# A change to a kernel

A Trainium2 kernel in raw Bass. Each change is traced through the code before it is run; then its result is given, and at the end why.

## The inputs

From the reference program:

~~~python
D_MODEL = 1024
BATCH = 1
SEQ = 256
DEPTH = 1
N_MEM = 256
D_MIX = D_MODEL
D_MLSTM = D_MIX // 2
N_MLSTM_HEADS = 4
MLSTM_HEAD_DIM = D_MLSTM // N_MLSTM_HEADS
MLSTM_CHUNK = 128
CONV_WIDTH = 5
D_GMLP = D_MIX - D_MLSTM
N_GMLP_GROUPS = 4
GMLP_GROUP_DIM = D_GMLP // N_GMLP_GROUPS
GMLP_CHUNK = 128
N_GATES = 4 * N_MLSTM_HEADS
PROJ_COLS = 4 * D_MLSTM + N_GATES + 2 * D_GMLP
N_XATTN_HEADS = 4
XATTN_HEAD_DIM = D_MODEL // N_XATTN_HEADS
N_EXPERT_GROUPS = 4
EXPERTS_PER_GROUP = 8
N_EXPERTS = N_EXPERT_GROUPS * EXPERTS_PER_GROUP
TOP_K_IN_GROUP = 2
D_EXPERT = D_MODEL // 2
MOE_BLOCK = 128
RMS_EPS = 1e-6
LN_EPS = 1e-5
NEG_INIT = -1e30
DEPTH_2 = 2
N_BRANCHES = 3
NORM_EPS = 1e-6
D_HYENA = 512
HYENA_EMB_DIM = 33
HYENA_FILTER_ORDER = 64
HYENA_FAST_DECAY_PCT = 0.3
HYENA_SLOW_DECAY_PCT = 1.5
HYENA_DECAY_TARGET = 1e-2
GLA_HEADS = 4
GLA_KEY_DIM = 512
GLA_VALUE_DIM = 512
GLA_HEAD_K = GLA_KEY_DIM // GLA_HEADS
GLA_HEAD_V = GLA_VALUE_DIM // GLA_HEADS
GLA_CHUNK = 64
def setup_inputs(seed=0):
    out = dict(first_inputs(seed))
    for name, value in second_inputs(seed + 1).items():
        if name != "x":
            out[name + "_2"] = value
    return out
def setup_inputs(seed=0):
    import zlib
    import numpy as np
    out = dict(_drawn_inputs(seed))
    spreads = {}
    factors = {'conv_b': 4.993, 'b_rg': 8.0, 'ln_v_b': 5.698}
    for name, (base, spread) in spreads.items():
        noise = np.random.default_rng([zlib.crc32(name.encode()), seed]).standard_normal(out[name].shape)
        drawn = base * np.exp(spread * noise) if base else spread * noise
        out[name] = jnp.asarray(drawn.astype(out[name].dtype))
    for name, factor in factors.items():
        out[name] = (out[name] * factor).astype(out[name].dtype)
    return out
~~~

## The kernel

This version passes the check below. Parts that the changes do not touch are left out, as marked.

~~~python
import concourse.bass as bass
from concourse import mybir
import contextlib
import numpy as np
F32 = mybir.dt.float32
F32R = mybir.dt.float32r
BF16 = mybir.dt.bfloat16
I32 = mybir.dt.int32
ALU = mybir.AluOpType
ACT = mybir.ActivationFunctionType
AX = mybir.AxisListType
T = 256
# ... lines 13 to 16 left out
U_MOE = 33
GROUPS = 16
UNITS_PER_GROUP = 12
U_B2 = U_MOE + GROUPS * UNITS_PER_GROUP
# ... lines 21 to 27 left out
N_UNITS = U_B2 + (2 * L_CHUNKS + 1) // 2
# ... lines 29 to 110 left out
    def up(self, *event):
        self.n += self.step
        if event:
            assert self.at.setdefault(event, self.n) == self.n, (self.sem.name, event)
        return self.sem, self.step
    def __getitem__(self, event):
        event = event if isinstance(event, tuple) else (event,)
        return self.sem, self.at[event] if self.known else self.at.get(event, 0)
    @property
    def now(self):
        return self.sem, self.n
class Port:
    def __init__(self, engine=None):
        self.engine, self.met, self.chunk = engine, {}, 0
    def wait_ge(self, sem, value):
        if self.met.get(sem.name, 0) < value:
            self.met[sem.name] = value
            if self.engine:
                self.engine.wait_ge(sem, value)
    def then_inc(self, sem, step):
        return self
    def matmul(self, *a, **k):
        return self.engine.matmul(*a, **k) if self.engine else self
    def transpose(self, *a):
        return self.engine.transpose(*a) if self.engine else self
    def activation(self, *a, **k):
        return self.engine.activation(*a, **k) if self.engine else self
    def preload_act_table_set(self, name):
        return self.engine.preload_act_table_set(name) if self.engine else self
    def tensor_tensor(self, *a):
        return self.engine.tensor_tensor(*a) if self.engine else self
    def tensor_scalar(self, *a):
        return self.engine.tensor_scalar(*a) if self.engine else self
    def scalar_tensor_tensor(self, *a):
        return self.engine.scalar_tensor_tensor(*a) if self.engine else self
    def tensor_copy(self, *a):
        return self.engine.tensor_copy(*a) if self.engine else self
    def tensor_reduce(self, *a):
        return self.engine.tensor_reduce(*a) if self.engine else self
    def tensor_tensor_scan(self, *a):
        return self.engine.tensor_tensor_scan(*a) if self.engine else self
    def tensor_tensor_reduce(self, *a):
        return self.engine.tensor_tensor_reduce(*a) if self.engine else self
    def bn_stats(self, *a):
        return self.engine.bn_stats(*a) if self.engine else self
    def bn_aggr(self, *a):
        return self.engine.bn_aggr(*a) if self.engine else self
    def reciprocal(self, *a):
        return self.engine.reciprocal(*a) if self.engine else self
    def memset(self, *a):
        return self.engine.memset(*a) if self.engine else self
    def dma_start(self, *a):
        return self.engine.dma_start(*a) if self.engine else self
    def watch(self, count):
        if self.engine:
            self.count = self.engine.value_load(count, min_val=0, max_val=512)
            self.seen = self.engine.mark_branch_hint_location()
    @contextlib.contextmanager
    def overflow(self, most):
        met = dict(self.met)
        if self.engine is None:
            yield
        else:
            name = str(self.engine.engine).split(".")[-1]
            self.engine.br_cond(self.count < most + 1, f"fits_{name}", f"over_{name}").branch_hint(self.seen)
            with self.engine.bass.body(f"over_{name}", valid_engines=[self.engine.engine]):
                yield
                self.engine.br(f"fits_{name}")
            self.engine.bass.switch_bb(f"fits_{name}")
        self.met = met
BASE = 16896
R = 7
NH = 6
LAHEAD = 4
CAP = 64
B2 = 2 * U_B2
MAGIC = 1.5 * 2.0 ** 23
C1, C2 = 6.28125, float(np.float32(2 * np.pi - 6.28125))
C3 = float(np.float32(2 * np.pi - 6.28125 - np.float64(np.float32(C2))))
PI_LO = float(np.nextafter(np.float32(np.pi), np.float32(0)))
SC = 128 ** -0.5
XS = 256 ** -0.5
CON_WIDTH = {"iota": 64, "onehot": 512, "cf": 130, "cb": 130, "m2": 64, "edge": 64, "lrone": 1}
LOW_ON_POOL = {1, 3} | {B2 + l * L_CHUNKS + L_AT[n] + i for l, n, i in
                        ((0, "v", 0), (0, "v", 3), (0, "g", 0), (0, "g", 2),
# ... lines 196 to 204 stand in the diff
    home = {u: u % R for u in range(U_MOE)}
    home.update(FIRST_HOMES)
    follow, u = {}, max(FIRST_HOMES) + 1
    for v in range(U_MOE, U_B2):
        slot = home[v]
        if u < LAST_UNIT.get(slot, N_UNITS):
            home[u] = slot
            follow[v] = u
            u += 1
    assert u == U_B2 + R
    for u in range(u, N_UNITS):
        home[u] = home[u - R]
    return home, follow
class Region:
    def __init__(self, nc, start, end):
        self.nc, self.o, self.end = nc, start, end
    def __call__(self, name, shape, dt=F32, keep=True):
        n = 2 if dt == BF16 else 4
        for w in shape[1:]:
            n *= w
        t = self.nc.alloc_sbuf_tensor_at(name, shape, dt, offset=self.o)
        if keep:
            self.o += (n + 31) // 32 * 32
        assert self.o <= self.end, (name, self.o, self.end)
        return t
class Memory:
    def __init__(self, nc):
        def at(name, shape, off, dt=F32):
            return nc.alloc_sbuf_tensor_at(name, shape, dt, offset=off)
        fix = Region(nc, BASE, 229344)
        self.X = fix("X", [128, 2, 1024])
        HA_AT = fix.o
        self.HA = fix("HA", [128, 8, 256], F32R)
        LA_AT = fix.o
        self.LA = fix("LA", [128, 8, 256], F32R)
        HB_AT = fix.o
        self.HB = fix("HB", [128, 8, 256], F32R)
        LB_AT = fix.o
        self.LB = fix("LB", [128, 8, 256], F32R)
        WH_AT = fix.o
        self.WH = fix("WH", [128, NH, 1024], F32R)
        self.PARS = fix("PARS", [128, N_PAR])
        CONS_AT = fix.o
        self.CONS = fix("CONS", [128, N_CON])
        self.SM = fix("SM", [128, 240])
        self.CNT = fix("CNT", [128, 8], I32)
        self.JNK = fix("JNK", [128, 2, 512], BF16)
        self.DIAG = fix("DIAG", [128, 2, 128])
        self.RING = fix("RING", [128, R, 2048], keep=False)
        self.RINGL = fix("RINGL", [128, R, 2048], F32R)
        Z, ZEND = fix.o, fix.end
        self.P = [nc.alloc_psum_tensor(f"P{i}", [128, 512], F32) for i in range(8)]
        z = Region(nc, Z, ZEND)
        self.KT = z("KT", [128, 8, 256])
        self.MEM = z("MEM", [128, 2, 1024], keep=False)
        self.VN = z("VN", [128, 2, 1024])
        self.IG = z("IG", [4, 2, 256])
        self.FG = z("FG", [4, 2, 256])
        self.RT1 = z("RT1", [4, 2, 256])
        self.NC = z("NC", [128, 2, 256])
        self.SI = z("SI", [4, 2, 128])
        self.KWR = z("KWR", [4, 2, 128])
        self.ONEROW = z("ONEROW", [4, 128])
        self.QP = z("QP", [128, 2, 260])
        self.QK = z("QK", [128, 8, 256])
        self.V1 = z("V1", [128, 2, 4, 130])
        self.SO = z("SO", [128, 2, 512])
        self.GV = z("GV", [128, 2, 512], keep=False)
        self.HS = z("HS", [128, 2, 512])
        self.GU = z("GU", [128, 4, 256])
        self.LNG = z("LNG", [128, 512])
        self.LNB = z("LNB", [128, 512])
        self.BS = z("BS", [128, 4, 128])
        self.WST = z("WST", [128, 4, 128])
        self.COLS = z("COLS", [128, 12, 4])
        self.MN = z("MN", [128, 2, 512])
        self.KW = z("KW", [128, 2, 2, 128])
        self.CA = z("CA", [128, 2, 2, 130])
        self.T1 = z("T1", [128, 2, 130])
        self.DN = z("DN", [128, 4])
        self.QX = at("QX", [128, 4, 256], Z + 16384)
        self.PX = at("PX", [128, 2, 2, 256], Z + 28672)
        self.PTX = at("PTX", [128, 2, 256], Z + 32768)
        K1_AT = ZEND - 8192
        WF_AT = Z + 34816
        WR_AT = WF_AT + 16384
        assert WR_AT + 8192 <= K1_AT - 8192
        z = Region(nc, Z, K1_AT - 8192)
        XT_AT = z.o
        self.XT = z("XT", [128, 2, 8, 256])
        self.ST = z("ST", [128, 2, 2, 256], F32R)
        GS_AT = z.o
        self.GS = z("GS", [128, 512])
        self.HT = z("HT", [128, 4, 128])
        self.YSH = z("YSH", [128, 1024], F32R)
        self.SS = z("SS", [128, 2, 256], F32R)
        self.SW = z("SW", [128, 2, 256])
        self.RS = z("RS", [128, 7, 64])
        self.MB = z("MB", [128, 2, 32], BF16)
        self.YSL = at("YSL", [128, 1024], CONS_AT + 4 * CON["le"], F32R)
        assert CON["le"] + 1024 <= CON["iota"]
        assert z.o <= WF_AT
        z.o = WF_AT
        self.GF2 = z("GF2", [128, 1024], keep=False)
        self.HF = z("HF", [128, 2, 2, 512])
        self.HBI = z("HBI", [1, 512])
        self.XTMP = z("XTMP", [128, 512])
# ... lines 312 to 319 stand in the diff
        self.WR = zr("WR", [128, 8, 36])
        self.WRH = zr("WRH", [128, 8, 36], F32R)
        self.WRL = zr("WRL", [128, 8, 36], F32R)
        self.LGT = zr("LGT", [36, 256])
        self.LG = zr("LG", [128, 2, 36])
        self.BRB = zr("BRB", [128, 36])
        self.BRD = zr("BRD", [36, 36])
        self.LTB = zr("LTB", [128, 128], BF16)
        self.ONB = zr("ONB", [128, 128], BF16)
        self.RXH = at("RXH", [128, 4, 256], Z + 16384, F32R)
        self.RXL = at("RXL", [128, 4, 256], Z + 28672, F32R)
        self.XN = at("XN", [128, 1024], Z + 28672)
        self.RUH = at("RUH", [128, 4, 256], Z, F32R)
        self.RUL = at("RUL", [128, 4, 256], Z + 4096, F32R)
        self.RT = at("RT", [128, 5, 64], Z + 16384)
        self.NHI = at("NHI", [128, 2, 1024], HB_AT, F32R)
        self.NLO = at("NLO", [128, 2, 1024], LB_AT, F32R)
        self.XN2 = at("XN2", [128, 2, 1024], WF_AT + 4096)
        self.H32 = at("H32", [128, 8, 256], XT_AT)
        self.WF = at("WF", [128, 4, 1024], WF_AT + 4096)
        assert WF_AT + 4096 + 16384 <= K1_AT - 8192
        self.GF = at("GF", [128, 2, 512], GS_AT)
        self.HTF = at("HTF", [128, 4, 256], GS_AT + 4096)
        self.K0W = at("K0W", [128, 2, 2, 512], HA_AT)
        self.K0 = at("K0", [128, 2, 2, 512], HB_AT)
        z = Region(nc, LA_AT, LA_AT + 8192)
        self.TF = z("TF", [128, 2, 2, 256])
        self.DEC = z("DEC", [128, 2, 512])
        self.K1 = at("K1", [128, 2, 2, 512], K1_AT)
        b2 = Region(nc, Z, K1_AT)
        self.MG = b2("MG", [128, 2, 1024])
        self.GSB = b2("GSB", [128, 2, 512])
        self.X0 = b2("X0", [128, 4, 256])
        self.ZV = b2("ZV", [128, 4, 256])
        self.QPC = b2("QPC", [128, 2, 260])
        self.CVT = b2("CVT", [128, 2, 256])
        QT_AT = b2.o
        self.QT = b2("QT", [128, 4, 256])
        KT_AT = b2.o
        self.KTT = b2("KTT", [128, 4, 256])
        VV_AT = b2.o
        self.VV = b2("VV", [128, 2, 512])
        LAB_AT = b2.o
        self.LAB = b2("LAB", [128, 2, 2, 512])
        QE_AT = b2.o
        self.QE = b2("QE", [128, 2, 2, 130])
        self.KE = b2("KE", [128, 2, 2, 128])
        self.QE2 = b2("QE2", [128, 2, 2, 130])
        self.KE2 = b2("KE2", [128, 2, 2, 128])
        OO_AT = b2.o
        self.GO = b2("OO", [128, 2, 512])
        SM_AT = b2.o
        self.QI = b2("QI", [128, 2, 128])
        self.ATT = b2("ATT", [128, 2, 128])
        self.AT2 = b2("AT2", [128, 2, 64])
        self.PW = b2("PW", [128, 4, 128], keep=False)
        self.KN = b2("KN", [128, 2, 128])
        self.UU = b2("UU", [128, 2, 128])
        self.W2A = b2("W2A", [128, 512])
        self.LRT = b2("LRT", [128, 256])
        self.CVT4 = at("CVT4", [128, 8, 128], LAB_AT)
        self.SGT = at("SGT", [128, 2, 512], KT_AT)
        self.PXP = at("PXP", [128, 4, 272], QE_AT)
        self.PSA = at("PSA", [128, 7, 272], LAB_AT)
        self.PH = at("PH", [128, 4, 256], LB_AT, F32R)
        self.PL = at("PL", [128, 4, 256], LB_AT + 4096, F32R)
        self.GH = at("GH", [128, 4, 256], LAB_AT, F32R)
        self.GL = at("GL", [128, 4, 256], LAB_AT + 4096, F32R)
        self.ZVN = at("ZVN", [128, 2, 512], KT_AT)
        self.TMP = at("TMP", [128, 2, 512], VV_AT)
        self.TAB = at("TAB", [128, 4, 2, 256], QE_AT)
        self.YY = at("YY", [128, 2, 2, 512], SM_AT)
        assert SM_AT + 8192 <= K1_AT
        self.HH = at("HH", [128, 4, 256], OO_AT, F32R)
        self.HL = at("HL", [128, 4, 256], QT_AT, F32R)
        self.GB = at("GB", [128, 1024], LAB_AT)
        self.YB = at("YB", [128, 2, 1024], Z)
        self.FH = at("FH", [128, 4, 256], HB_AT, F32R)
        self.FL = at("FL", [128, 4, 256], HB_AT + 4096, F32R)
        self.GEL = at("GEL", [128, 2, 256], QT_AT)
# ... lines 400 to 407 left out
        for name, off in (("ek1", K1_AT), ("ef2", WF_AT + 8192), ("ef1", WF_AT), ("ewr", WR_AT), ("egs", Z + 20480),
                          ("ez", K1_AT - 8192), ("ext", Z + 8192), ("eha", HA_AT), ("ela", LA_AT), ("ew0", WH_AT),
                          ("ew1", WH_AT + 8192), ("ew2", WH_AT + 16384)):
# ... lines 411 to 450 left out
class Signals:
    def __init__(self, nc):
# ... lines 453 to 457 left out
        self.unit = signal("unit")
        self.turned = signal("turned")
        self.turn = signal("turn")
        self.product = signal("product")
# ... lines 462 to 498 left out
        self.hw1_in, self.hw2_in, self.hw3_in = (signal(n, 16) for n in ("hw1_in", "hw2_in", "hw3_in"))
# ... lines 500 to 508 left out
def hi_half(e, m, s, c):
# ... lines 510 to 512 left out
    elif c >= B2:
        slot = f"ew{(c - B2) // 2}"
        e.wait_ge(*s.unit[max(u for u in range(U_MOE, U_B2) if m.home[u] == slot)])
# ... lines 516 to 561 left out
def rstd_diagonal(e, m, s, tag, t, before=None):
# ... lines 563 to 1340 left out
def sync_attend(e, m, s, A):
# ... lines 1342 to 1346 left out
    for u in range(30, U_MOE):
# ... lines 1348 to 1716 left out
    e.wait_ge(*s.square["moe", 1, 1])
    rstd_mean(e, m, s, "moe", 1)
    for q in range(4):
        vector_route_upper(e, m, s, 1, q)
    rstd_end(e, m, s, "moe", 1)
    vector_scale(e, m, s, "moe", 1)
    e.wait_ge(*s.norm_hi["moe", 0])
    e.scalar_tensor_tensor(m.NLO[:, 0, :], m.X[:, 0, :], m.SM[:, 12:13], plain(m.NHI[:, 0, :]), ALU.mult,
                           ALU.subtract).then_inc(*s.norm_lo.up("moe", 0))
    e.wait_ge(*s.turn["logits"])
    e.wait_ge(*s.scale["moe", 1])
    e.wait_ge(*s.drain["bias"])
    for t in range(2):
        e.scalar_tensor_tensor(m.LG[:, t, :], m.P[1][:, t * 36:(t + 1) * 36], m.SM[:, 12 + t:13 + t], m.BRB[:, :], ALU.mult,
                               ALU.add).then_inc(*s.drain.up("logits", t))
    groups, experts = m.LG[:, :, 0:4], m.LG[:, :, 4:36].rearrange("p t (g e) -> p t g e", g=4)
    gm, gx = route_row(m, 0, 2), route_row(m, 0, 4)[:, 2:4]
    max1, max2, ohg, tmg, tm = (route_small(m, 4, 8 * i, 8) for i in range(5))
    eix = route_row(m, 4, 48)[:, 40:48]
    all4 = (128, 2, 4, 8)
    g8, g4, g32 = (lambda i: route_8(m, i)), (lambda i: route_4(m, i)), (lambda i: route_32(m, i))
    e.wait_ge(*s.drain["logits", 1])
    max_of(e, s, groups, gm, "group")
    max_of(e, s, experts, max1, "first")
    not_max(e, s, groups, gm, tm, "group")
    not_max(e, s, experts, max1, g4(NE), "first")
    numbered(e, m, s, tm, "group")
    numbered(e, m, s, g8(NE), "first")
    first_of(e, s, tm, gx, "group")
    first_of(e, s, g8(NE), eix, "first")
    one_hot(e, m, s, tm, gx, ohg, "group")
    one_hot(e, m, s, g8(NE), eix, g8(OH1), "first")
    e.tensor_tensor(tmg, groups, spread(gm, 128, 2, 4), ALU.subtract).then_inc(*s.vec.up("group gaps"))
    e.wait_ge(*s.vec["hot", "first"])
    e.scalar_tensor_tensor(g32(5), g32(OH1), -3e38, m.LG[:, :, 4:36], ALU.mult, ALU.add).then_inc(*s.vec.up("others"))
    e.tensor_tensor(g4(ONE), spread(ohg, *all4), g4(OH1), ALU.mult).then_inc(*s.vec.up("one"))
    second = max2.rearrange("p t g -> p (t g)")
    e.wait_ge(*s.vec["others"])
    max_of(e, s, g8(5), second, "second")
    not_max(e, s, g8(5), second, g8(NE), "second")
    numbered(e, m, s, g8(NE), "second")
    first_of(e, s, g8(NE), eix, "second")
    one_hot(e, m, s, g8(NE), eix, g8(OH2), "second")
    e.wait_ge(*s.vec["hot", "second"])
    e.tensor_tensor(g4(TWO), spread(ohg, *all4), g4(OH2), ALU.mult).then_inc(*s.vec.up("two"))
    e.wait_ge(*s.vec["two"])
    e.tensor_tensor(m.MB[:, :, :], g32(ONE), g32(TWO), ALU.add).then_inc(*s.vec.up("chosen"))
    e.wait_ge(*s.vec["chosen"])
    e.tensor_scalar(g32(1), m.MB[:, :, :], 1000.0, -1000.0, ALU.mult, ALU.add).then_inc(*s.vec.up("not chosen"))
    e.wait_ge(*s.product["places"])
    e.wait_ge(*s.vec["not chosen"])
    e.tensor_tensor(g32(1), m.P[1][:, 128:192].rearrange("p (t c) -> p t c", t=2), g32(1), ALU.add).then_inc(*s.vec.up("places"))
def vector_route_weights(e, m, s):
    max1, max2, ohg, tmg, tm = (route_small(m, 4, 8 * i, 8) for i in range(5))
    pt, qd, w1, w2 = (route_row(m, 3, 2 * i + 2)[:, 2 * i:2 * i + 2] for i in range(4))
    one, two, weights = route_32(m, ONE), route_32(m, TWO), route_32(m, 5)
    e.tensor_tensor(tm, max2, max1, ALU.subtract).then_inc(*s.vec.up("gaps"))
    e.wait_ge(*s.vec["gaps"])
    e.tensor_tensor(tm, tm, ohg, ALU.mult).then_inc(*s.vec.up("its gap"))
    e.wait_ge(*s.vec["its gap"])
    e.tensor_reduce(qd, tm, AX.X, ALU.add).then_inc(*s.vec.up("expert gap"))
    e.wait_ge(*s.func["group exp"])
    e.tensor_reduce(pt, tmg, AX.X, ALU.add).then_inc(*s.vec.up("group sum"))
    e.wait_ge(*s.vec["group sum"])
    e.reciprocal(pt, pt).then_inc(*s.vec.up("group weight"))
    e.wait_ge(*s.func["expert exp"])
    e.tensor_scalar(w1, qd, 1.0, None, ALU.add).then_inc(*s.vec.up("w1 under"))
    e.wait_ge(*s.vec["w1 under"])
    e.reciprocal(w1, w1).then_inc(*s.vec.up("w1 over"))
    e.wait_ge(*s.vec["w1 over"])
    e.tensor_tensor(w1, w1, pt, ALU.mult).then_inc(*s.vec.up("w1"))
    e.wait_ge(*s.vec["w1"])
    e.tensor_tensor(w2, w1, qd, ALU.mult).then_inc(*s.vec.up("w2"))
    e.wait_ge(*s.vec["w2"])
    for t in range(2):
        e.tensor_scalar(weights[:, t, :], one[:, t, :], w1[:, t:t + 1], None, ALU.mult).then_inc(*s.vec.up("weight 1", t))
        e.wait_ge(*s.vec["weight 1", t])
        e.scalar_tensor_tensor(weights[:, t, :], two[:, t, :], w2[:, t:t + 1], weights[:, t, :], ALU.mult,
                               ALU.add).then_inc(*s.vec.up("weight", t))
    e.wait_ge(*s.vec["weight", 1])
# ... lines 1797 to 1803 stand in the diff
FILTER_SINE = ((6,), (14,), (), ())
def filter_steps(steps, g):
    n = g - FILTER_FIRST
    return [(n // 4, i) for i in steps[n % 4]] if 0 <= n < 8 else []
def gather_steps(g):
    G = g // 2 + 1
    return [(G, i) for i in ((4, 5) if g % 2 else (2, 3))] if G < GROUPS // 2 else []
def turn_steps(g):
    G = 0 if g == 0 else g // 2 + 1
    return [(G, 7), (G, 8)] if (g == 0 or g % 2) and G < GROUPS // 2 else []
ALL_PARTS = ((0, 0), (0, 1), (1, 0), (1, 1))
def combine_parts(g, late):
    if g == 0 or g == GROUPS - 1:
        return ()
    if g == GROUPS - 2:
        return ALL_PARTS[2:] if late else ALL_PARTS[:2]
    return ALL_PARTS if late else ()
def sync_experts(e, m, s, A):
    e.wait_ge(*s.product["places"])
    e.wait_ge(*s.vec["places"])
    fetch(e, m, s, A, 51)
    for v in range(U_MOE, U_B2):
        if v == first_unit(14):
            watch_count(e, m, s)
        if v == first_unit(15):
            sync_general(e, m, s, A)
# ... lines 1830 to 1851 stand in the diff
    for step in (2, 3, 4, 5):
        tensor_prepare(e, m, s, 0, step)
    for g in range(GROUPS):
        if g == GROUPS - 2:
            watch_count(e, m, s)
        for which in range(2):
            for kp in range(4):
                tensor_products(e, m, s, g, which, kp)
        for G, step in gather_steps(g):
            tensor_prepare(e, m, s, G, step)
        for t, n in combine_parts(g, False):
            tensor_combine_part(e, m, s, g - 1, t, n)
        b = m.next_misc(("hidden", g))
        e.wait_ge(*s.drain["hidden", g])
        for sig, event in m.free[b]:
            e.wait_ge(*sig[event])
        for k in range(4):
            p = e.transpose(m.P[b][:, k * 128:(k + 1) * 128], m.GS[:, k * 128:(k + 1) * 128], m.con("ident"))
        p.then_inc(*s.turn.up("hidden", g))
        m.free[b] = [(s.evac, ("hidden", g))]
        for G, step in turn_steps(g):
            tensor_prepare(e, m, s, G, step)
        for t, n in combine_parts(g, True):
            tensor_combine_part(e, m, s, g - 1, t, n)
        for l, i in filter_steps(FILTER_PRODUCTS, g):
            tensor_filter(e, m, s, l, i)
        for k in range(4):
            tensor_down(e, m, s, g, k)
        if g == GROUPS - 2:
            tensor_combine(e, m, s, g)
            tensor_general(e, m, s)
def tensor_prepare(e, m, s, G, step):
    if step in (2, 3, 4, 5):
        q = step - 2
        b = m.next_misc(("xt", G, q))
        e.wait_ge(*s.vec["slots", G])
        e.wait_ge(*s.norm_lo["moe", 0])
        e.wait_ge(*s.gained["moe"])
        for sig, event in m.free[b]:
            e.wait_ge(*sig[event])
        for k in (2 * q, 2 * q + 1):
            out, kc = m.P[b][:, (k % 2) * 256:(k % 2) * 256 + 256], slice(k * 128, (k + 1) * 128)
            for t in range(2):
                e.matmul(out, m.NHI[:, t, kc], m.SS[:, t, :], start=t == 0, stop=False)
                p = e.matmul(out, m.NLO[:, t, kc], m.SS[:, t, :], start=False, stop=t == 1)
        p.then_inc(*s.gathered.up(G, q))
        m.free[b] = [(s.drain, ("xt", G, q))]
    if step in (7, 8):
        b = m.next_misc(("swt", G, step - 7))
        e.wait_ge(*s.vec["slot weights", G])
        for sig, event in m.free[b]:
            e.wait_ge(*sig[event])
        for t in range(2):
            p = e.transpose(m.P[b][:, t * 128:(t + 1) * 128], m.SW[:, t, (step - 7) * 128:(step - 6) * 128], m.con("ident"))
        p.then_inc(*s.turn.up("swt", G, step - 7))
        m.free[b] = [(s.drain, ("places", G, step - 7))]
def tensor_products(e, m, s, g, which, kp):
    G, r, u = g // 2, (g // 2) % 2, first_unit(g) + 4 * which + kp
    w = m.slot[m.home[u]]
    e.wait_ge(*s.landed[m.home[u]][u])
    e.wait_ge(*s.drain["xt", G, kp])
    for sig, event in m.free[which]:
        e.wait_ge(*sig[event])
    for q in range(2):
        k = 2 * kp + q
        for x in range(2):
            c = (g % 2) * 128 + x * 64
            p = e.matmul(m.P[which][x * 64:(x + 1) * 64, :], m.XT[:, r, k, c:c + 64],
                         w[:, x * 1024 + q * 512:x * 1024 + q * 512 + 512], start=k == 0, stop=k == 7)
    p.then_inc(*s.unit.up(u))
    if kp == 3:
        m.free[which] = [(s.drain, ("hidden", g))] if which else [(s.evac, ("silu", g))]
def tensor_down(e, m, s, g, k):
    u = first_unit(g) + 8 + k
    w = m.slot[m.home[u]]
    e.wait_ge(*s.landed[m.home[u]][u])
    e.wait_ge(*s.evac["hidden", g])
    for n in range(2):
        for sig, event in m.free[2 + n]:
            e.wait_ge(*sig[event])
        for x in range(2):
            p = e.matmul(m.P[2 + n][x * 64:(x + 1) * 64, :], m.HT[:, k, x * 64:(x + 1) * 64],
                         w[:, x * 1024 + n * 512:x * 1024 + n * 512 + 512], start=k == 0, stop=k == 3)
    p.then_inc(*s.unit.up(u))
    if k == 3:
        m.free[2], m.free[3] = [(s.drain, ("y", g, 0))], [(s.drain, ("y", g, 1))]
def tensor_combine(e, m, s, g):
    for t in range(2):
        for n in range(2):
            tensor_combine_part(e, m, s, g, t, n)
def tensor_combine_part(e, m, s, g, t, n):
    b = m.next_misc(("combined", g, t, n))
    place = m.ST[:, (g // 2) % 2, g % 2, t * 128:(t + 1) * 128]
    e.wait_ge(*s.drain["places", g // 2, g % 2])
    e.wait_ge(*s.evac["y", g, n])
    for sig, event in m.free[b]:
        e.wait_ge(*sig[event])
    e.matmul(m.P[b][:, :], place, m.YSH[:, n * 512:(n + 1) * 512], start=True, stop=False)
    e.wait_ge(*s.drain["y", g, n])
    e.matmul(m.P[b][:, :], place, m.YSL[:, n * 512:(n + 1) * 512], start=False,
             stop=True).then_inc(*s.combined.up(g, t, n))
    m.free[b] = [(s.drain, ("moe", g, t, n))]
def tensor_filter(e, m, s, l, i):
    if i in (0, 8):
        b = m.next_misc(("sine", l, i))
        if i == 0:
            e.wait_ge(*s.hw1_in[l])
            e.wait_ge(*s.zpos_in[0])
        else:
            e.wait_ge(*s.hw2_in[l])
            e.wait_ge(*s.func["sine", l, 0])
# ... lines 1963 to 1969 stand in the diff
        b = m.next_misc(("filter", l, t, n))
        e.wait_ge(*s.func["sine", l, 8])
        e.wait_ge(*s.hw3_in[l])
        for sig, event in m.free[b]:
            e.wait_ge(*sig[event])
        e.matmul(m.P[b][:, :], m.FA[:, t * 128:(t + 1) * 128], m.W3[:, n * 512:(n + 1) * 512], start=True,
                 stop=True).then_inc(*s.product.up("taps", l, t, n))
        m.free[b] = [(s.drain, ("taps", l, t, n))]
    if 22 <= i < 26:
        kind, h = (i - 22) // 2, i % 2
        b = m.next_misc(("spectrum", l, kind, h))
        e.wait_ge(*s.vec["even", l, 1])
        e.wait_ge(*s.dft_in[0])
        for sig, event in m.free[b]:
            e.wait_ge(*sig[event])
        for t in range(2):
            p = e.matmul(m.P[b][:, :], m.TF[:, kind, t, h * 128:(h + 1) * 128], m.HF[:, kind, t, :], start=t == 0,
                         stop=t == 1)
        p.then_inc(*s.product.up("filter", l, kind, h))
        m.free[b] = [(s.evac, ("filter", l, kind, h))]
def scalar_experts(e, m, s):
    e.preload_act_table_set("silu_and_others")
    for g in range(GROUPS):
        if g == GROUPS - 2:
            watch_count(e, m, s)
        for l, i in filter_steps(FILTER_SINE, g - 1):
            scalar_filter(e, m, s, l, i)
        e.wait_ge(*s.unit[first_unit(g) + 3])
        if g:
            e.wait_ge(*s.turn["hidden", g - 1])
        e.activation(m.GS[:, :], m.P[0][:, :], ACT.Silu).then_inc(*s.evac.up("silu", g))
        e.wait_ge(*s.turn["hidden", g])
        if g:
            e.wait_ge(*s.unit[first_unit(g) - 1])
        e.activation(m.HT[:, :, :], m.P[m.bank["hidden", g]][:, :].rearrange("p (k s) -> p k s", k=4),
                     ACT.Copy).then_inc(*s.evac.up("hidden", g))
        for G, step in turn_steps(g):
            scalar_prepare(e, m, s, G, step)
        for l, i in filter_steps(FILTER_PRODUCTS, g):
            scalar_filter(e, m, s, l, i)
        e.wait_ge(*s.unit[first_unit(g) + 11])
        if g:
            e.wait_ge(*s.combined[g - 1, 1, 1])
        e.wait_ge(*s.evac["weights", g // 2, g % 2])
        for n in range(2):
            e.activation(m.YSH[:, n * 512:(n + 1) * 512], m.P[2 + n][:, :], ACT.Copy,
                         scale=slot_weight(m, g)).then_inc(*s.evac.up("y", g, n))
        if g == GROUPS - 2:
            scalar_general(e, m, s)
def slot_weight(m, g):
    c = 184 + 2 * ((g // 2) % 2) + g % 2
    return m.SM[:, c:c + 1]
def scalar_prepare(e, m, s, G, step):
    h = step - 7
    e.wait_ge(*s.turn["swt", G, h])
    e.wait_ge(*s.square.now)
    if G:
        e.wait_ge(*s.evac["weights", G - 1, h])
    if G > 1:
        e.wait_ge(*s.drain["y", 2 * G - 4 + h, 1])
    e.activation(m.JNK[:, h, 0:256], m.P[m.bank["swt", G, h]][:, 0:256], ACT.Copy,
                 accum_out=slot_weight(m, 2 * G + h)).then_inc(*s.evac.up("weights", G, h))
def scalar_filter(e, m, s, l, i):
    if i in (6, 14):
        e.wait_ge(*s.vec["sine", l, i - 6])
        e.activation(m.FA[:, :], m.FA[:, :], ACT.Sin).then_inc(*s.func.up("sine", l, i - 6))
# ... lines 2036 to 2042 stand in the diff
    watch_count(e, m, s)
    gpsimd_general(e, m, s)
    e.wait_ge(*s.evac["filter", 0, 1, 1])
    e.wait_ge(*s.combined[GROUPS - 2, 1, 1])
    e.tensor_copy(m.K0[:, :, :, :], m.K0W[:, :, :, :]).then_inc(*s.gained.up("filter"))
def vector_experts(e, m, s):
    vector_prepare(e, m, s, 0, 1)
    most = route_row(m, 6, 1)
    e.tensor_reduce(most, m.P[1][:, 192:224], AX.X, ALU.max).then_inc(*s.count.up("most"))
    e.wait_ge(*s.count["most"])
    e.tensor_copy(m.CNT[:, 0:1], most).then_inc(*s.count.up("ready"))
    for step in (2, 3, 4, 5):
        vector_prepare(e, m, s, 0, step)
    vector_route_weights(e, m, s)
    vector_prepare(e, m, s, 0, 6)
    vector_prepare(e, m, s, 1, 1)
    for g in range(GROUPS):
        if g == GROUPS - 2:
            watch_count(e, m, s)
        G = g // 2 + 1
        for l, i in filter_steps(FILTER_EARLY, g - 1):
            vector_filter(e, m, s, l, i)
        if g and G < GROUPS // 2:
            vector_prepare(e, m, s, G, 6 if g % 2 else 1)
        e.wait_ge(*s.evac["silu", g])
        e.wait_ge(*s.unit[first_unit(g) + 7])
        e.tensor_tensor(m.GS[:, :], m.P[1][:, :], m.GS[:, :], ALU.mult).then_inc(*s.drain.up("hidden", g))
        for G, step in gather_steps(g):
            vector_prepare(e, m, s, G, step)
        for t, n in combine_parts(g, False):
            vector_combine_part(e, m, s, g - 1, t, n)
        for G, step in turn_steps(g):
            vector_prepare(e, m, s, G, step)
        for t, n in combine_parts(g, True):
            vector_combine_part(e, m, s, g - 1, t, n)
        for l, i in filter_steps(FILTER_LATE, g):
            vector_filter(e, m, s, l, i)
        e.wait_ge(*s.unit[first_unit(g) + 11])
        if g:
            e.wait_ge(*s.combined[g - 1, 1, 1])
        for n in range(2):
            e.wait_ge(*s.evac["y", g, n])
            e.scalar_tensor_tensor(m.YSL[:, n * 512:(n + 1) * 512], m.P[2 + n][:, :], slot_weight(m, g),
                                   plain(m.YSH[:, n * 512:(n + 1) * 512]), ALU.mult,
                                   ALU.subtract).then_inc(*s.drain.up("y", g, n))
        if g == GROUPS - 2:
            vector_combine(e, m, s, g)
            vector_general(e, m, s)
def vector_prepare(e, m, s, G, step):
    pair = slice(4 * G, 4 * G + 4)
    if step == 1:
        e.wait_ge(*s.vec["places"])
        e.wait_ge(*s.gained["moe"])
        if G:
            e.wait_ge(*s.gathered[G - 1, 3])
            e.wait_ge(*s.vec["slot weights", G - 1])
        for t in range(2):
            p = e.tensor_tensor(m.SS[:, t, :].rearrange("p (e c) -> p e c", e=4),
                                m.con("iota").unsqueeze(1).broadcast_to([128, 4, 64]),
                                spread(route_32(m, 1)[:, t, pair], 128, 4, 64), ALU.is_equal)
        p.then_inc(*s.vec.up("slots", G))
    if step in (2, 3, 4, 5):
        q = step - 2
        e.wait_ge(*s.gathered[G, q])
        if G > 1:
            e.wait_ge(*s.unit[first_unit(2 * G - 3) + 7])
        if G % 2:
            e.wait_ge(*s.unit[39])
        e.tensor_tensor(m.XT[:, G % 2, 2 * q:2 * q + 2, :], m.P[m.bank["xt", G, q]][:, :].rearrange("p (k s) -> p k s", k=2),
                        spread(m.PARS[:, PAR["g_moe"] + 2 * q:PAR["g_moe"] + 2 * q + 2], 128, 2, 256),
                        ALU.mult).then_inc(*s.drain.up("xt", G, q))
    if step == 6:
        if G:
            e.wait_ge(*s.turn["swt", G - 1, 1])
        e.wait_ge(*s.vec["weight", 1])
        e.wait_ge(*s.vec["slots", G])
        e.tensor_tensor(m.SW[:, :, :].rearrange("p t (e c) -> p t e c", e=4),
                        plain(m.SS[:, :, :]).rearrange("p t (e c) -> p t e c", e=4),
                        spread(route_32(m, 5)[:, :, pair], 128, 2, 4, 64), ALU.mult).then_inc(*s.vec.up("slot weights", G))
    if step in (7, 8):
# ... lines 2123 to 2136 left out
def vector_filter(e, m, s, l, i):
    if 0 <= i < 7 or 8 <= i < 15:
# ... lines 2139 to 2141 left out
        if j == 0:
            e.wait_ge(*s.product["sine", l, first])
            if l:
                e.wait_ge(*s.product["filter", 0, 1, 1])
            e.tensor_scalar(m.FA[:, :], m.P[m.bank["sine", l, first]][0:64, 0:256], hp(2 if first else 0),
                            hp(3 if first else 1), ALU.add, ALU.mult).then_inc(*s.drain.up("sine", l, first))
        if j == 1:
            e.wait_ge(*s.drain["sine", l, first])
# ... lines 2150 to 2158 left out
        if j == 6:
            e.wait_ge(*s.vec["reduce", l, first, 5])
            e.tensor_scalar(m.FA[:, :], m.FA[:, :], PI_LO, -PI_LO, ALU.min, ALU.max).then_inc(*s.vec.up("sine", l, first))
# ... lines 2162 to 2184 left out
def sync_general(e, m, s, A):
    with e.overflow(CAP):
# ... lines 2187 to 2189 left out
        for ex in range(32):
            u = U_MOE + (ex // 2) * UNITS_PER_GROUP
# ... lines 2192 to 2297 left out
def sync_layer(e, m, s, A, l):
    first = lambda name, i=0: chunk_of(l, name, i) // 2
    start = U_B2 if l == 0 else first("v")
    e.wait_ge(*(s.stream[chunk_of(0, "ffn", 61)] if l else s.unit[U_B2 - 1]))
# ... lines 2302 to 2643 left out
    before = (l - 1, 1)
# ... lines 2645 to 2885 left out
    before = {"pb": None, "gb": "pb", "hb": "gb"}[which]
# ... lines 2887 to 2910 left out
def gpsimd_layer(e, m, s, l):
    low = [c for c in sorted(LOW_ON_POOL) if chunk_of(l, "v") <= c < chunk_of(l, "ffn")]
    tail = [c for c in sorted(LOW_ON_POOL) if c >= chunk_of(1, "v") and c < chunk_of(1, "g")] if l == 0 else []
    e.wait_ge(*(s.stream[chunk_of(0, "ffn", 61)] if l else s.unit[U_B2 - 1]))
# ... lines 2915 to 3219 left out
        product = m.P[m.bank[chunks[0], t]][:, :]
# ... lines 3221 to 3310 left out
def host_arrays(I):
# ... lines 3312 to 3344 left out
    for g in range(GROUPS):
        u = U_MOE + g * UNITS_PER_GROUP
# ... lines 3347 to 3351 left out
    for l in range(2):
        c0 = 2 * U_B2 + l * L_CHUNKS
# ... lines 3354 to 3374 left out
        up, dn = I["ffn_w_up_2"][l], kt(I["ffn_w_down_2"][l])
# ... lines 3376 to 3415 left out
    out = {
# ... lines 3417 to 3423 left out
        "hw1": I["hy_filt_w1_2"], "hw2": I["hy_filt_w2_2"], "hw3": I["hy_filt_w3_2"], "hbias": I["hy_bias_2"],
# ... lines 3425 to 3440 left out
~~~

## The check

Each version is built for the chip and then run in the instruction-level simulator with its race detector on. The run must end, and the outputs must be finite and agree with the reference within bounds. A version can fail by a data race, a semaphore race, a deadlock, NaN or inf, wrong values, a read of memory that it has not written, or a refusal by the build. The simulator fills memory that was never written with NaN and refuses most reads of bytes that still belong to an earlier tile. The race detector takes semaphore waits and drains, with what follows from them, as order. Queue order serves between TensorE's matmuls and transposes, except in the row-tile case below; on another engine it does not order a compute instruction's write after an earlier compute instruction's read, whatever the distance. It also counts as data races, when nothing orders them, two engines on one PSUM bank and 32-partition quadrant, reads included; two matmuls from different row tiles of one tiling mode into one bank and quadrant; and two Pool instructions in which different Q7 cores both read or both write the same 16 partitions, the cores being counted from each operand's start partition. A wait on an engine's compute instruction covers its earlier compute instructions. Most reads of SBUF or PSUM bytes last written under another tensor's name are refused, padding included.

## Change 1, to the kernel above

~~~diff
--- before.py
+++ after.py
@@ -196,9 +196,9 @@
                          (1, "v", 0), (1, "v", 1), (1, "v", 3), (1, "g", 0), (1, "g", 2),
                          (0, "ffn", 12), (1, "ffn", 12))}
 EXTRA = ("ek1", "egs", "ez", "ef2", "ef1", "ext", "eha", "ela", "ew0", "ew1", "ew2", "ewr")
-ONCE = U_MOE + 12
-LAST_UNIT = {"egs": ONCE, "ext": ONCE, "ef1": U_MOE + 28, "ef2": U_MOE + 28, "eha": U_MOE + 28, "ela": U_MOE + 28,
-             "ewr": U_MOE + 28, "ek1": U_MOE + 6 * UNITS_PER_GROUP, "ez": U_B2, "ew0": U_B2, "ew1": U_B2, "ew2": U_B2}
+ONCE, TABLES_FREE, K1_FREE = U_MOE + 12, U_MOE + 5 * UNITS_PER_GROUP, U_MOE + 13 * UNITS_PER_GROUP
+LAST_UNIT = {"egs": ONCE, "ext": ONCE, "ef1": TABLES_FREE, "ef2": TABLES_FREE, "eha": TABLES_FREE, "ela": TABLES_FREE,
+             "ewr": TABLES_FREE, "ek1": K1_FREE, "ez": U_B2, "ew0": U_B2, "ew1": U_B2, "ew2": U_B2}
 FIRST_HOMES = {33: "ek1", 34: "egs", 35: "ez", 36: "ef2", 37: "ef1", 38: 5, 40: 6, 41: "eha", 42: "ela", 43: 0, 39: "ext",
                44: 1, 45: "ew0", 46: 2, 47: 3, 48: 4, 49: "ew1", 50: "ew2", 51: "ewr"}
 def homes():
@@ -312,8 +312,8 @@
         self.W3 = z("W3", [64, 1024])
         assert z.o == WR_AT
         self.ZP = z("ZP", [33, 256])
-        self.W1 = z("W1", [33, 64])
-        self.W2 = z("W2", [64, 64])
+        self.W1 = z("W1", [33, 2, 64])
+        self.W2 = z("W2", [64, 2, 64])
         self.FA = z("FA", [64, 256])
         self.FB = z("FB", [64, 256])
         zr = Region(nc, WR_AT, z.end)
@@ -1797,7 +1797,7 @@
     e.scalar_tensor_tensor(route_32(m, 2), route_32(m, 1), float(CAP), weights, ALU.is_ge, ALU.mult).then_inc(*s.vec.up("left over"))
 def first_unit(g):
     return U_MOE + g * UNITS_PER_GROUP
-FILTER_FIRST = 4
+FILTER_FIRST = 7
 FILTER_PRODUCTS = ((0,), (8,), (16, 17, 18, 19), (22, 23, 24, 25))
 FILTER_LATE = ((0,), (8,), (16, 17, 18, 19), ())
 FILTER_EARLY = ((1, 2, 3, 4, 5, 6), (9, 10, 11, 12, 13, 14), (20, 21), ())
@@ -1830,22 +1830,23 @@
         if v in m.follow:
             e.wait_ge(*s.unit[v])
             fetch(e, m, s, A, m.follow[v])
-        if v == first_unit(3):
+        if v == first_unit(FILTER_FIRST - 1):
             sync_tables(e, m, s, A)
             sync_filter(e, m, s, A, 0)
-        if v == first_unit(8):
+        if v == first_unit(FILTER_FIRST + 4):
             sync_filter(e, m, s, A, 1)
     e.dma_start(m.GF2[:, :], A["g_final"].partition_broadcast(128)).then_inc(*s.g_final_in.up(0))
 def sync_tables(e, m, s, A):
-    e.wait_ge(*s.unit[60])
+    e.wait_ge(*s.unit[TABLES_FREE - 1])
     e.dma_start(m.TF[:, :, :, :], A["dft"][:, 0:1024]).then_inc(*s.dft_in.up(0))
     e.dma_start(m.DEC[:, :, :], A["decay"]).then_inc(*s.decay_in.up(0))
     e.dma_start(m.ZP[:, :], A["zpos"]).then_inc(*s.zpos_in.up(0))
+    for l in range(2):
+        e.dma_start(m.W1[:, l, :], A["hw1"][l]).then_inc(*s.hw1_in.up(l))
+        e.dma_start(m.W2[:, l, :], A["hw2"][l]).then_inc(*s.hw2_in.up(l))
 def sync_filter(e, m, s, A, l):
     if l:
         e.wait_ge(*s.product["filter", 0, 1, 1])
-    e.dma_start(m.W1[:, :], A["hw1"][l]).then_inc(*s.hw1_in.up(l))
-    e.dma_start(m.W2[:, :], A["hw2"][l]).then_inc(*s.hw2_in.up(l))
     e.dma_start(m.W3[:, :], A["hw3"][l]).then_inc(*s.hw3_in.up(l))
     e.dma_start(m.HBI[:, :], A["hbias"][l].unsqueeze(0)).then_inc(*s.hbias_in.up(l))
 def tensor_experts(e, m, s):
@@ -1963,7 +1964,7 @@
         for sig, event in m.free[b]:
             e.wait_ge(*sig[event])
         x, w = (m.ZP, m.W1) if i == 0 else (m.FA, m.W2)
-        e.matmul(m.P[b][0:64, 0:256], w[:, :], x[:, :], start=True, stop=True).then_inc(*s.product.up("sine", l, i))
+        e.matmul(m.P[b][0:64, 0:256], w[:, l, :], x[:, :], start=True, stop=True).then_inc(*s.product.up("sine", l, i))
         m.free[b] = [(s.drain, ("sine", l, i))]
     if 16 <= i < 20:
         t, n = (i - 16) // 2, i % 2
@@ -2036,7 +2037,7 @@
     if 22 <= i < 26:
         kind, h = (i - 22) // 2, i % 2
         e.wait_ge(*s.product["filter", l, kind, h])
-        e.wait_ge(*s.unit[first_unit(7)])
+        e.wait_ge(*s.unit[(K1_FREE if l else TABLES_FREE) - 1])
         e.activation((m.K1 if l else m.K0W)[:, kind, h, :], m.P[m.bank["spectrum", l, kind, h]][:, :],
                      ACT.Copy).then_inc(*s.evac.up("filter", l, kind, h))
 def gpsimd_experts(e, m, s):
~~~

### Trace

1. The hunks, in order.
 - Constants: TABLES_FREE = 33+60 = 93 and K1_FREE = 33+156 = 189. `ef1, ef2, eha, ela, ewr` move from bound 61 to 93, and `ek1` from 105 to 189.
 - Memory: `W1` becomes [33, 2, 64] and `W2` becomes [64, 2, 64], in the WR_AT area.
 - `FILTER_FIRST` goes from 4 to 7.
 - `sync_experts`: tables and filter 0 move to v = first_unit(6) = 105, filter 1 to v = first_unit(11) = 165.
 - `sync_tables`: waits unit 92 and now issues both layers' `W1` and `W2` loads on `hw1_in` and `hw2_in`. `sync_filter` loses them.
 - `tensor_filter` reads `w[:, l, :]`.
 - `scalar_filter` waits unit 92 (l=0) or unit 188 (l=1) before writing `K0W` or `K1`.

2. Homes. Does `assert u == U_B2 + R` still hold? U_B2 = 33+192 = 225. FIRST_HOMES covers 33..51, 19 units over 12 extras and 7 ring slots.
 - First trips: v=33 (`ek1`) takes u=52. v=34 (`egs`, bound 45) takes none. v=35 takes 53, v=36 takes 54, v=37 takes 55, and v=39 (`ext`) takes none. v=51 (`ewr`) takes 68.
 - Second lap: v=52..68 take 69..85. v=69 (`ek1`) takes 86, v=70 takes 87, v=71 (`ef2`) takes 88, v=72 (`ef1`) takes 89, 73 and 74 take 90 and 91, and v=75 (`eha`) takes 92. v=76 (`ela`) meets u=93 and retires.
 - End: no extra may take u >= 225, so after v=224 only the seven ring slots hold pending units, 225..231, and u = 232. The assertion holds. At least seven slots always stay live, so `home[v]` exists at each v.

3. Are the retired slots free when overwritten? `HF` fills WF_AT..+8192 (`ef1`). `HBI`, `XTMP` and `W3` fill the next 8192 (`ef2`). `ZP`, `W1`, `W2`, `FA`, `FB` lie in `ewr`. `TF` and `DEC` lie in `ela`, `K0W` in `eha`. Every unit there is at most 92, and `e.wait_ge(*s.unit[TABLES_FREE - 1])` covers unit 92 and all earlier TensorE instructions. `K0W` is written after unit 92, and `K1` after unit 188, the highest possible in `ek1`. These accesses close.

4. Space. Old WR area: 1024+256+256+1024+1024 = 3584 bytes. New: 1024+512+512+1024+1024 = 4096, below the 8192 asserted free at WR_AT. Each width is a multiple of 32 bytes, so no padding arises. The matmul reads `W1[:, l, :]`: 33 partitions, 64 contiguous columns, the same operand shape as before. Each half is written under `W1` by its own DMA. Legal.

5. Filter schedule. `n = g - 7`, so l=0 runs at g=7..10 and l=1 at g=11..14.
 - First: at g=7 TensorE runs step 0, vector drains it late in g=7 and runs steps 1..6 at g=8; the sine follows on ScalarE at g=8.
 - Middle: step 0 of l=1 comes at g=11.
 - Last: at g=14 steps 22..25 wait `s.vec["even", 1, 1]`, which vector makes at the head of g=14 through FILTER_EARLY (20, 21). That comes before vector's wait for silu 14. ScalarE's copy waits unit 188, the end of group 12. No cycle appears.

6. Does the sync queue block itself? At v=105 it waits unit 92 and then loads; the first TensorE need is at g=7 after its gate and up products. By then fetches run about a slot rotation ahead of v. At v=165 it waits `product["filter", 0, 1, 1]`, issued in g=10, whose units are at most 164. Those are already fetched, and layer 0's `W3` was loaded at v=105. This closes.

7. The moved weight loads. Before, layer 1's `W1` load stood behind `e.wait_ge(*s.product["filter", 0, 1, 1])`, which follows the layer 0 matmul and its wait on `hw1_in`. The wait did two jobs: it protected the single `W1` buffer, and it kept the second load's increments away from the first wait. Separate halves make the first job unnecessary. Is the second still done?
 The new loop issues, with no wait between: `W1[:, 0]` with `hw1_in` up to 16, `W2[:, 0]` with `hw2_in` up to 16, `W1[:, 1]` with `hw1_in` up to 32, `W2[:, 1]` with `hw2_in` up to 32. `signal(n, 16) for n in ("hw1_in", "hw2_in", "hw3_in")` gives one semaphore per name, so both layers share it.

8. TensorE at g=7 does `e.wait_ge(*s.hw1_in[0])`, that is value >= 16. Which increments can meet it? The Trainium skill's DMA page states that participating SDMA engines finish independently, completion is not FIFO per issuing engine, and two DMAs in flight on one semaphore can satisfy the lower wait before the first has landed.
 In numbers: a 33-partition load uses the largest k <= 16 dividing 33, so k = 11. The sequencer writes the other 5 at once. Two such loads give 10 at once; 6 further completions, from either load, make 16. Up to eleven engine shares of `W1[:, 0, :]` may then be missing. For `W2`, 64 partitions give k = 16, and 16 completions mixed from the two loads meet `hw2_in[0]`.

9. Does some other wait order the loads before the TensorE wait? At step 0 it also waits `zpos_in[0]`, a different DMA issued earlier, which says nothing about `W1`. For `hw2_in[0]`, the added wait is `s.func["sine", l, 0]`, which depends on the step 0 product and not on the loads. `free[b]` waits concern PSUM. Several groups of time may pass, but elapsed time is not an order. The suspicion stands: the wait for 16 can be met by different increments.

10. Other shared semaphores. `hw3_in` and `hbias_in` keep the `product["filter", 0, 1, 1]` wait before layer 1, after TensorE has passed `hw3_in[0]`. The `dft_in`, `decay_in` and `zpos_in` loads occur once. The suspicion is confined to `hw1_in` and `hw2_in`.

11. `GF2` lies over the first half of `HF`, now read until g=14. After the loop sync has waited on the last followed unit. The rotation near the end has eleven slots, seven of them ring, so that unit is at least 220. The `HF` matmuls stand before unit 209 on TensorE, whose matmuls complete in program order. This closes.
 `WF` in the overflow path covers WF_AT+4096 to WR_AT+4096, thus `HF`'s second half and the filter weights. Its waits in `sync_general` are left out, so nothing is concluded.

12. Weighing: homes, space, slot reuse and the schedule hold. The certain fault, present on every schedule, is that layer 0's and layer 1's `W1` loads share `hw1_in` with nothing between them, while TensorE waits for the intermediate 16. The wait for 16 alone does not cover the read of `W1[:, 0, :]`. The forecast is a semaphore race, at the `hw1_in` loads or their wait.

Verdict before the run: it fails with a semaphore race (chance of passing: 6 in 100).

### Result

The version failed with a semaphore race.

~~~text
SemaphoreRace: PE (I-9864) waits for semaphore $172 hw1_in >= 16, which can be met by SP (I-450) (incremented it to 16) and also by SP (I-452) (incremented it to 32): on hardware the wait may pass after either.
~~~

## Trying a fix

Steps 7 and 8 found this fault. PE's I-9864 is the `hw1_in[0]` wait for 16; SP's I-450 and I-452, incrementing to 16 and 32, are the two unseparated `W1` loads. The `hw2_in` loads are unseparated too. Both waits must count both loads.

~~~diff
--- before.py
+++ after.py
@@ -1957,8 +1957,8 @@
         b = m.next_misc(("sine", l, i))
         if i == 0:
-            e.wait_ge(*s.hw1_in[l])
+            e.wait_ge(*s.hw1_in[1])
             e.wait_ge(*s.zpos_in[0])
         else:
-            e.wait_ge(*s.hw2_in[l])
+            e.wait_ge(*s.hw2_in[1])
             e.wait_ge(*s.func["sine", l, 0])
         for sig, event in m.free[b]:
~~~

Waiting for event 1 means 32, the whole total of two loads of 16, so no other increments can meet it and both halves have landed. All four loads are issued together in `sync_tables`, before any dependence on the filter, so no cycle arises. Layer 1 asks for the same 32. The `WF` waits left out could hide a second fault, but unit 212 appears to be waited on before `sync_general`, after the `HF` matmuls. A pass is likely. Chance of passing: 86 in 100.

The patched version passed the check.

The pass confirms that a wait for 32 removes the ambiguity on `hw1_in`; the `hw2_in` line was not tested alone, and the patched version was not run on a chip. The patch cures the fault: each wait counts both increments. It gives up only layer 0's freedom to start before layer 1's `W1` and `W2` have landed. The loop in `sync_tables` is another place to mend, with one semaphore for each load; the waits then need not count both loads, as the try says they must.

## Why change 1 failed

A wait for at least a count is safe from a further increment when that increment is ordered after the wait or after the increments that it counted. The message shows the ambiguity, and the Trainium skill's DMA page gives the ground for it: two DMAs in flight on one semaphore can fill the lower count before the first has landed.

Before the change, layer 1's loads stood in `sync_filter` behind a product that follows TensorE's waits for 16 on both semaphores.

After it, the wait for 16 alone does not show that `W1[:, 0, :]` has landed. Sync issues these loads after its wait for unit 105, in group 6, and TensorE's step 0 comes after unit 124, in group 7; that interval by itself orders nothing. Whether a chip would read too early was not run, and the lines of `fetch`, whose loads Sync issues in between, are left out.

The trace in hindsight. The forecast of change 1 was right, and steps 7 to 9 decided it. Step 8's split holds for 33 partitions: 11 engines and 5 immediate counts per load. Its "Up to eleven engine shares" is too many. By the Trainium skill's DMA page both loads use the same eleven engines, and an increment lands only after every earlier write from its engine, so at least 3 of the 6 further completions belong to the first load and at most eight of its shares can be missing. The ambiguity remains.

One remark in step 9 is false: "Several groups of time may pass". Sync reaches `sync_tables` only after `e.wait_ge(*s.unit[v])` for v=105, in group 6, and step 0 stands in group 7 after unit 124, so less than two groups lie between. The conclusion, that elapsed time is not an order, does not need the remark.

Step 11 left the overflow path open, resting on left-out lines. The patched version passed with that layout unchanged, though the result does not say whether the run took the path. The printed loop orders its start: v=212 is still followed, so sync has waited for unit 212 before `sync_general` at v=213, and the last `HF` matmuls stand before unit 209 on TensorE.

To carry over. When loads that share a DMA semaphore are moved ahead of the wait that separated them, check that the next load's increments are still ordered after each lower wait, or after the increments that it counts, even if the buffers no longer overlap.
